# A change to a kernel

A Trainium2 kernel in Tile. Each change is traced through the code before it is run; then its result is given, and at the end why.

## The inputs

From the reference program:

~~~python
D_MODEL = 2048
BATCH = 1
SEQ = 256
DEPTH = 1
HEAD_DIM_A = 64
HQ_A = 16
HKV_A = 4
GQA_GROUP = HQ_A // HKV_A
WINDOW = 128
ROPE_THETA = 10000.0
H_B = 4
DK_B = D_MODEL // 2 // H_B
DV_B = D_MODEL // H_B
GK_RANK = 16
GK_NORMALIZER = 16.0
CHUNK = 64
D_FF = ((8 * D_MODEL // 3 + 255) // 256) * 256
CONV_WIDTH = 3
EPS = 1e-6
Q_A = HQ_A * HEAD_DIM_A
KV_A = HKV_A * HEAD_DIM_A
QK_B = H_B * DK_B
V_B = H_B * DV_B
SPLIT_SIZES = (Q_A, KV_A, KV_A, QK_B, QK_B, V_B, GK_RANK, V_B, D_MODEL, D_MODEL)
IN_COLS = sum(SPLIT_SIZES)
kernel_name = "hybrid_swa_gla_convffn_block"
_drawn_inputs = setup_inputs
def setup_inputs(seed: int = 0) -> dict:
    key = jax.random.key(seed)
    ks = jax.random.split(key, 24)
    def nrm(k, shape, scale):
        return jax.random.normal(k, shape, jnp.float32) * scale
    L, D = DEPTH, D_MODEL
    return {
        "x": nrm(ks[0], (BATCH, SEQ, D), 1.0),
        "c": nrm(ks[1], (BATCH, D), 1.0),
        "positions": jnp.broadcast_to(jnp.arange(SEQ, dtype=jnp.int32), (BATCH, SEQ)),
        "w_mod": nrm(ks[2], (L, D, 6 * D), 0.5 * D ** -0.5),
        "b_mod": nrm(ks[3], (L, 6 * D), 0.02),
        "mix_norm_pre": 1.0 + nrm(ks[4], (L, D), 0.02),
        "mix_norm_post": 1.0 + nrm(ks[5], (L, D), 0.02),
        "w_in": nrm(ks[6], (L, D, IN_COLS), D ** -0.5),
        "attn_sinks": nrm(ks[7], (L, HQ_A), 0.5),
        "w_gk_up": nrm(ks[8], (L, GK_RANK, QK_B), GK_RANK ** -0.5),
        "b_gk": nrm(ks[9], (L, QK_B), 0.1),
        "gla_norm": 1.0 + nrm(ks[10], (L, DV_B), 0.02),
        "w_branch_attn": nrm(ks[11], (L, Q_A, D), Q_A ** -0.5),
        "w_branch_gla": nrm(ks[12], (L, V_B, D), V_B ** -0.5),
        "w_out": nrm(ks[13], (L, D, D), D ** -0.5),
        "ffn_norm_pre": 1.0 + nrm(ks[14], (L, D), 0.02),
        "ffn_norm_post": 1.0 + nrm(ks[15], (L, D), 0.02),
        "w_up": nrm(ks[16], (L, D, 2 * D_FF), D ** -0.5),
        "conv_w": nrm(ks[17], (L, CONV_WIDTH, 2 * D_FF), CONV_WIDTH ** -0.5),
        "conv_b": nrm(ks[18], (L, 2 * D_FF), 0.02),
        "w_down": nrm(ks[19], (L, D_FF, D), D_FF ** -0.5),
    }
def setup_inputs(seed=0):
    import zlib
    import numpy as np
    out = dict(_drawn_inputs(seed))
    spreads = {}
    factors = {'mix_norm_pre': 5.344,
     'mix_norm_post': 8.0,
     'attn_sinks': 200.0,
     'b_gk': 4.575,
     'gla_norm': 8.0,
     'ffn_norm_pre': 20.514,
     'ffn_norm_post': 93.373,
     'conv_b': 22.205}
    for name, (base, spread) in spreads.items():
        noise = np.random.default_rng([zlib.crc32(name.encode()), seed]).standard_normal(out[name].shape)
        drawn = base * np.exp(spread * noise) if base else spread * noise
        out[name] = jnp.asarray(drawn.astype(out[name].dtype))
    for name, factor in factors.items():
        out[name] = (out[name] * factor).astype(out[name].dtype)
    return out
~~~

## The kernel

This version passes the check below. Parts that the changes do not touch are left out, as marked.

~~~python
from contextlib import ExitStack
import numpy as np
import concourse.bass as bass
import concourse.tile as tile
from concourse import mybir
from concourse._compat import with_exitstack
F32 = mybir.dt.float32
F32R = mybir.dt.float32r
I32 = mybir.dt.int32
AF = mybir.ActivationFunctionType
ALU = mybir.AluOpType
AX = mybir.AxisListType
ET = mybir.EngineType
P = 128
D = 2048
KC = D // P
TOK = 256
EPS = 1e-6
NFF = 44
NG = 22
HW = 1024
C_ID, C_INV, C_MASK, C_SCAN = 0, 128, 160, 416
C_END = 672
V_BMOD, V_PRE1, V_POST1, V_PRE2, V_POST2, V_BGK, V_SINK = 0, 96, 112, 128, 144, 160, 168
V_END = 184
W_GN, W_CW, W_CB = 0, 512, 512 + 264
W_END = 512 + 352
@with_exitstack
def block_kernel(ctx: ExitStack, tc: tile.TileContext, x, cvec, pos, idn, cst, vec, vec2, gmask,
# ... lines 30 to 32 left out
    const = ctx.enter_context(tc.tile_pool(name="const", bufs=1))
    big = ctx.enter_context(tc.tile_pool(name="big", bufs=1))
    rawp = ctx.enter_context(tc.tile_pool(name="rawp", bufs=6))
    hip = ctx.enter_context(tc.tile_pool(name="hip", bufs=3))
    lop = ctx.enter_context(tc.tile_pool(name="lop", bufs=3))
    tmp = ctx.enter_context(tc.tile_pool(name="tmp", bufs=6))
    sgp = ctx.enter_context(tc.tile_pool(name="sgp", bufs=3))
    vbp = ctx.enter_context(tc.tile_pool(name="vbp", bufs=2))
    sm = ctx.enter_context(tc.tile_pool(name="sm", bufs=4))
    psp = ctx.enter_context(tc.tile_pool(name="psp", bufs=1, space=bass.MemoryType.PSUM))
    def bank(i):
        return psp.tile([P, 512], F32, name=f"ps{i}", tag=f"b{i}")
    def region(tag, shape, name, dt=F32):
        return big.tile(shape, dt, name=name, tag=tag)
    def t2k():
        return tmp.tile([P, 512], F32, name="t2k", tag="t2k")
    def small(n, tag):
        return sm.tile([P, n], F32, name=tag, tag=tag)
    S = {}
    ident = const.tile([P, P], F32, name="ident")
    nc.sync.dma_start(out=ident, in_=idn)
    ccol = const.tile([P, KC], F32, name="ccol")
# ... lines 55 to 59 left out
    vc = const.tile([P, V_END], F32, name="vc")
    nc.sync.dma_start(out=vc, in_=vec)
    posi = const.tile([P, 2], I32, name="posi")
    cs = const.tile([P, C_END - P], F32, name="cs")
    vc2 = const.tile([P, W_END], F32, name="vc2")
    gm = const.tile([P, P], I32, name="gm")
    sqj = const.tile([P, 512], mybir.dt.bfloat16, name="sqj")
    def late_consts():
        nc.sync.dma_start(out=vc2[:, W_CW:], in_=vec2[:, W_CW:])
        nc.sync.dma_start(out=cs, in_=cst[:, P:])
        nc.sync.dma_start(out=gm, in_=gmask)
        nc.sync.dma_start(out=posi, in_=pos)
    def cc(o, n):
        return cs[:, o - P:o - P + n]
    onec = const.tile([P, 1], F32, name="onec")
    nc.gpsimd.memset(onec, 1.0)
    modc = const.tile([P, 96], F32, name="modc")
    acol = const.tile([P, 32], F32, name="acol")
    gcol = const.tile([P, 32], F32, name="gcol")
    mhalf = const.tile([P, 4], F32, name="mhalf")
    nc.gpsimd.memset(mhalf, -0.5)
    hx = region("H", [P, KC, 2, TOK], "h", F32R)
    h_hi, h_lo = hx[:, :, 0], hx[:, :, 1]
    def rstd_of(ss, n, denom):
        ms = small(n, f"ms{n}")
        nc.vector.tensor_scalar(out=ms, in0=ss, scalar1=1.0 / denom, scalar2=EPS, op0=ALU.mult, op1=ALU.add)
        rs = small(n, f"rs{n}")
        nc.gpsimd.tensor_tensor(rs, ms, mhalf[:, :n], op=ALU.pow)
        return rs
    def diag_of(rs):
        dg = sgp.tile([P, P], F32, name="diag", tag="diag", bufs=2)
        nc.vector.tensor_scalar(out=dg, in0=ident, scalar1=rs, scalar2=None, op0=ALU.mult)
        return dg
# ... lines 93 to 100 left out
        def c_diag(n):
            dg = t2k()
            for j in range(4):
                nc.vector.tensor_scalar(out=dg[:, j * P:(j + 1) * P], in0=ident, scalar1=ccol[:, 4 * n + j:4 * n + j + 1],
                                        scalar2=None, op0=ALU.mult)
            ps = bank(n)
            nc.tensor.matmul(out=ps, lhsT=ones[:, :P], rhs=dg, start=True, stop=True)
            return ps
        def c_copy(n, ps):
            nc.scalar.copy(cact[:, n * 512:(n + 1) * 512], ps)
        def sums(t):
            ssx = small(2, "ssx")
            nc.vector.scalar_tensor_tensor(out=junk[:, t, :HW], in0=xh[:, t, :HW], scalar=1.0, in1=xh[:, t, :HW],
                                           op0=ALU.mult, op1=ALU.mult, accum_out=ssx[:, 0:1])
            nc.scalar.activation(junk[:, t, HW:], xh[:, t, HW:], AF.Square, accum_out=ssx[:, 1:2])
            return ssx
        def scale(ssx):
            ssy = small(1, "ssy")
            nc.vector.tensor_tensor(ssy, ssx[:, 0:1], ssx[:, 1:2], op=ALU.add)
            return diag_of(rstd_of(ssy, 1, float(D)))
# ... lines 121 to 139 left out
    items = []
    def mod_item(idx, post=None):
        items.append(dict(kind="mod", src=wM[idx], n=D, idx=idx, post=post))
    def bias_item(c):
        items.append(dict(kind="bias", src=wS[c], n=D, c=c))
    def w_item(src, n, mm, side=1, hold=None):
        items.append(dict(kind="w", src=src, n=n, mm=mm, side=side, hold=hold))
    def mod_proc(it, half, raw):
# ... lines 148 to 159 left out
    def bias_proc(it, half, raw):
        c = it["c"]
        sh = modc[:, c:c + 1]
        if c == 0 and half == 0:
            S["E"] = region("E", [P, 2, D], "bias_v")
        acc = S["E"][:, 0, half * HW:(half + 1) * HW]
        if c == 0:
            nc.vector.tensor_scalar(out=acc, in0=raw, scalar1=sh, scalar2=None, op0=ALU.mult)
        else:
            nc.vector.scalar_tensor_tensor(out=acc, in0=raw, scalar=sh, in1=acc, op0=ALU.mult, op1=ALU.add)
        if c == KC - 1 and half:
            side.append(bias_side())
    def load(it, half):
        w = min(it["n"], HW)
        raw = rawp.tile([P, HW], F32, name="raw", tag="raw")
        it["raw", half] = raw[:, :w]
        nc.sync.dma_start(out=raw[:, :w], in_=it["src"][:, half * HW:half * HW + w])
    def prep(it, half):
        raw = it.pop(("raw", half))
# ... lines 179 to 187 left out
        else:
            hi = hip.tile([P, HW], F32R, name="hi", tag="hi")
            lo = lop.tile([P, HW], F32R, name="lo", tag="lo")
# ... lines 191 to 196 left out
    side = []
    at_bufs = []
    def side_step(n=1):
        for _ in range(n):
            while side:
                try:
                    next(side[0])
                    break
                except StopIteration:
                    side.pop(0)
    def mm3(o, lh, ll, rh, rl, start, stop):
        nc.tensor.matmul(out=o, lhsT=lh, rhs=rh, start=start, stop=False)
        nc.tensor.matmul(out=o, lhsT=lh, rhs=rl, start=False, stop=False)
        nc.tensor.matmul(out=o, lhsT=ll, rhs=rh, start=False, stop=stop)
    def split_to(hi_ap, lo_ap, src_ap):
        nc.scalar.copy(hi_ap, src_ap)
        nc.vector.tensor_tensor(lo_ap, src_ap, hi_ap.bitcast(F32), op=ALU.subtract)
    def outer_mm(c, n_all, x_of, evac, split=False, mid=None):
        def one(c, t, n, hi, lo):
            xh_, xl_ = x_of()
            i = 4 * t + n
            if c == 0:
                S["acc", i] = bank(i)
            ns = slice((n % 2) * 512, (n % 2 + 1) * 512)
            ts = slice(t * P, (t + 1) * P)
            mm3(S["acc", i], xh_(c)[:, ts], xl_(c)[:, ts], hi[:, ns], lo[:, ns], c == 0, c == n_all - 1)
            if c == n_all - 1:
                evac(t, n, S["acc", i])
        def go(it, half, hi, lo):
            if not split or c < n_all - 3:
                for n in (2 * half, 2 * half + 1):
                    for t in range(2):
                        one(c, t, n, hi, lo)
                return
            for n in (2 * half, 2 * half + 1):
                one(c, 0, n, hi, lo)
            S["held", c, half] = (hi, lo)
            if c == n_all - 1 and half == 1:
                cs_ = range(n_all - 3, n_all)
                for c_, n in [(c_, n) for c_ in cs_ for n in range(4)] if mid else [(c_, n) for n in range(4) for c_ in cs_]:
                    if n == 2 and c_ == n_all - 1 and mid:
                        mid()
                    one(c_, 1, n, *S["held", c_, n // 2])
        return go
    def half_mm(bi, half, hi, lo, x2, nk):
        if half == 0:
            S["hb"] = bank(bi)
        ps = S["hb"]
        for j in range(8):
            c = half * 8 + j
            fs = slice(j * P, (j + 1) * P)
            a = (ps, hi[:, fs], x2[:, c].rearrange("p s t -> p (s t)"))
            b = (ps[:, :TOK], lo[:, fs], x2[:, c, 0])
            for o, w, m in ((a, b) if c < nk - 1 else (b, a)):
                nc.tensor.matmul(out=o, lhsT=w, rhs=m, start=c == 0 and o is ps, stop=c == nk - 1 and o is ps)
        return ps if (half + 1) * 8 == nk else None
    def halves(o, ps, scale=1.0):
        nc.scalar.activation(o, ps[:, TOK:], AF.Copy, scale=scale)
        nc.vector.scalar_tensor_tensor(out=o, in0=ps[:, :TOK], scalar=scale, in1=o, op0=ALU.mult, op1=ALU.add)
        return o
    def make_h1(c):
        def go():
            a = acol[:, c:c + 1]
            nc.vector.scalar_tensor_tensor(out=a, in0=modc[:, 16 + c:17 + c], scalar=1.0,
                                           in1=vc[:, V_PRE1 + c:V_PRE1 + c + 1], op0=ALU.add, op1=ALU.mult)
            nc.scalar.activation(h_hi[:, c], xnT[:, c], AF.Copy, scale=a)
            nc.vector.scalar_tensor_tensor(out=h_lo[:, c], in0=xnT[:, c], scalar=a, in1=h_hi[:, c].bitcast(F32),
                                           op0=ALU.mult, op1=ALU.subtract)
        return go
    def make_h2(c):
        def go():
            ht = t2k()[:, :TOK]
            nc.scalar.activation(ht, xnT[:, c], AF.Identity, scale=acol[:, c:c + 1], bias=modc[:, c:c + 1])
            split_to(h_hi[:, c], h_lo[:, c], ht)
        return go
    def h_of():
        return lambda c: h_hi[:, c], lambda c: h_lo[:, c]
    def evac_1(t, n, ps):
        if t == 0 and n == 0:
            S["C"] = region("C", [P, 4096], "qkv")
            S["qkv"] = S["C"][:, 0:3072].rearrange("p (t n) -> p t n", t=2)
            S["vb", 3] = vbp.tile([P, 2, 512], F32, name="vb", tag="vb")
        dst = S["vb", 3][:, t] if n == 3 else S["qkv"][:, t, n * 512:(n + 1) * 512]
        if t == 0:
            nc.scalar.copy(dst, ps)
        else:
            nc.vector.tensor_copy(dst, ps)
    for c in range(KC):
        mod_item(16 + c, post=make_h1(c))
        w_item(wS[c], D, outer_mm(c, KC, h_of, evac_1), side=0)
    def evac_2(t, n, ps):
        if t == 0 and n == 0:
            S["gs"] = region("A", [P, 2, D], "gs")
        g = S["gs"][:, t, n * 512:(n + 1) * 512]
        nc.scalar.activation(g, ps, AF.Silu)
        nc.vector.tensor_tensor(g, g, vc2[:, W_GN:W_GN + 512], op=ALU.mult)
    for c in range(KC):
        mod_item(c, post=make_h2(c))
        w_item(wOG[c], D, outer_mm(c, KC, h_of, evac_2), side=0)
        if c == 12:
            items[-1]["start"] = lambda: nc.sync.dma_start(out=vc2[:, :W_CW], in_=vec2[:, :W_CW])
    cos2 = const.tile([P, 2, 64], F32, name="cos2")
    sin2 = const.tile([P, 2, 64], F32, name="sin2")
    def rope_tables():
        posf = small(2, "posf")
        nc.vector.tensor_copy(posf, posi)
        tb = t2k()
        ang, kk, r = (tb[:, i * 64:(i + 1) * 64] for i in range(3))
# ... lines 305 to 307 left out
        MAGIC = 12582912.0
# ... lines 309 to 314 left out
        src = ang
# ... lines 316 to 318 left out
        PI = 3.1415925
# ... lines 320 to 327 left out
        nc.vector.tensor_scalar(out=sin2[:, :, 0:32], in0=sin2[:, :, 32:64], scalar1=-1.0, scalar2=None,
                                op0=ALU.mult)
    def gk_mm(it, half, hi, lo):
        ps = bank(0)
        for c in range(KC):
            nc.tensor.matmul(out=ps[:32], lhsT=hi[:, c * 32:(c + 1) * 32], rhs=hx[:, c].rearrange("p s t -> p (s t)"),
                             start=c == 0, stop=c == KC - 1)
        S["bsc"] = bf1[:, 0]
        halves(S["bsc"][:32, 8], ps[:32])
# ... lines 337 to 369 left out
    def qk_mm(f, n):
        def go(it, half, hi, lo):
            if n == 0 and half == 0:
                S["qkb"] = bf1[:, 1]
            ps = half_mm(1 - n % 2, half, hi, lo, hx, KC)
            if ps is None:
                return
            halves(S["qkb"][:, f], ps, 0.0625 if f < 8 else 1.0)
            if n % 4 == 3:
                side.append(gla_scores(n // 4))
        return go
    bias_q = list(range(KC))
    rest = list(range(32, 48)) + list(range(64, 80)) + list(range(48, 64))
    def extra(k=1):
        for _ in range(k):
            if bias_q:
                bias_item(bias_q.pop(0))
            elif rest:
                mod_item(rest.pop(0))
    w_item(wGK, 256, gk_mm, side=0)
# ... lines 390 to 402 left out
    def make_at():
        for i in range(4):
            if i < 2:
                a = S["C"][:, 3072 + 384 * i:3456 + 384 * i].rearrange("p (a b) -> p a b", a=3)
            else:
                a = const.tile([P, 3, P], F32, name=f"at{i}")
            nc.gpsimd.memset(a, 0.0)
            at_bufs.append(a)
# ... lines 411 to 416 left out
        def v4(a):
            return a.rearrange("p (f n c) -> p f n c", f=2, c=64)
        def v3(a):
            return a.rearrange("p (f t) -> p f t", f=2)
# ... lines 421 to 456 left out
        at = at_bufs[h]
# ... lines 458 to 474 left out
    def gla_out(h):
        at = at_bufs[h]
        vb = S["vb", h]
        gs = S["gs"]
        on = []
        ss = small(2, "ssg")
        pss = []
        for t in range(2):
# ... lines 483 to 490 left out
            nc.scalar.activation(o, ps, AF.Square, accum_out=ss[:, t:t + 1])
            on.append(o)
        rs = rstd_of(ss, 2, 512.0)
        for t in range(2):
            nc.vector.scalar_tensor_tensor(out=on[t], in0=pss[t], scalar=rs[:, t:t + 1],
                                           in1=gs[:, t, h * 512:(h + 1) * 512], op0=ALU.mult, op1=ALU.mult)
        yield
        if "ob" not in S:
            S["ob"] = region("BF", [P, 16, 2, TOK], "ob", F32R)
        ob_hi, ob_lo = S["ob"][:, :, 0], S["ob"][:, :, 1]
        for t in range(2):
            pt = bank(6 + t)
            for j in range(4):
                nc.tensor.transpose(pt[:, j * P:(j + 1) * P], on[t][:, j * P:(j + 1) * P], ident)
            split_to(ob_hi[:, 4 * h:4 * h + 4, t * P:(t + 1) * P], ob_lo[:, 4 * h:4 * h + 4, t * P:(t + 1) * P],
                     pt.rearrange("p (j t) -> p j t", t=P))
        S["outs"] = S.get("outs", 0) + 1
        yield
    def drain_outs():
        while S.get("outs", 0) < 4:
            side_step()
    def blk_mm(bi, u):
        def go(it, half, hi, lo):
            if u == 0 and half == 0:
                S["bacc"] = [bank(2 - 2 * (bi % 2)), bank(3 - 2 * (bi % 2))]
            acc = S["bacc"]
            for t in range(2):
                ts = slice(t * P, (t + 1) * P)
                for kk in range(2):
                    c = u * 4 + half * 2 + kk
                    ns = slice(kk * 512, (kk + 1) * 512)
                    mm3(acc[t], h_hi[:, c, ts], h_lo[:, c, ts], hi[:, ns], lo[:, ns], c == 0, c == KC - 1)
            if u < 3 or half == 0:
                return
            if bi == 0:
                v = vbp.tile([P, 2, 512], F32, name="vb", tag="vb")
            else:
                v = S["E"][:, 1, (bi - 1) * 1024:bi * 1024].rearrange("p (t e) -> p t e", t=2)
            S["vb", bi] = v
            for t in range(2):
                nc.scalar.copy(v[:, t], acc[t])
            side.append(gla_out(bi))
            if bi == 2:
                side.append(attn_side())
        return go
    for bi in range(3):
        for u in range(4):
            w_item(wV[bi, u], D, blk_mm(bi, u))
            if u != 1 or bi == 2:
                extra()
    def bias_side():
        on = t2k()[:, :P]
        nc.gpsimd.memset(on, 1.0)
        onr = sgp.tile([P, P], F32R, name="ones", tag="diag", bufs=2)
        nc.scalar.copy(onr, on)
        for pair in ((3, 0), (1, 2)):
            parts = []
            for n in pair:
                hl = [tmp.tile([P, 512], F32R, name="bias_s", tag="t2k") for _ in range(2)]
                split_to(hl[0], hl[1], S["E"][:, 0, n * 512:(n + 1) * 512])
                parts.append(hl)
            yield
            for n, hl in zip(pair, parts):
                ps = bank(4 + n)
                for i in range(2):
                    nc.tensor.matmul(out=ps, lhsT=onr, rhs=hl[i], start=i == 0, stop=i == 1)
                for t in range(2):
                    dst = S["vb", 3][:, t] if n == 3 else S["qkv"][:, t, n * 512:(n + 1) * 512]
                    nc.vector.tensor_tensor(dst, ps, dst, op=ALU.add)
        yield
        yield from gla_out(3)
    def attn_side():
        qkv = S["qkv"]
        S["E2"] = region("E", [P, 4096], "tT")
        tT = S["E2"][:, 0:2560].rearrange("p (c t) -> p c t", t=TOK)
        oa = region("A", [P, 8, 2, TOK], "oa", F32R)
        oa_hi, oa_lo = oa[:, :, 0], oa[:, :, 1]
        S["oa"] = oa
        amask = cc(C_MASK, 256)
        for t in range(2):
            for n in range(3):
                w = 512 if n < 2 else 256
                nh = w // 64
                rw = qkv[:, t, n * 512:n * 512 + w].rearrange("p (h d) -> p h d", d=64)
                s3 = t2k()[:, :w].rearrange("p (h d) -> p h d", d=64)
                cb = cos2[:, t].unsqueeze(1).to_broadcast([P, nh, 64])
                sa = sin2[:, t, 0:32].unsqueeze(1).to_broadcast([P, nh, 32])
                sb = sin2[:, t, 32:64].unsqueeze(1).to_broadcast([P, nh, 32])
                nc.vector.tensor_tensor(s3[:, :, 0:32], rw[:, :, 32:64], sa, op=ALU.mult)
                nc.vector.tensor_tensor(s3[:, :, 32:64], rw[:, :, 0:32], sb, op=ALU.mult)
                nc.vector.tensor_tensor(rw, rw, cb, op=ALU.mult)
                nc.vector.tensor_tensor(rw, rw, s3, op=ALU.add)
            yield
        yield
        for t in range(2):
            for q, (c0, n) in enumerate(((0, 4), (4, 4), (8, 2))):
                pt = bank((6, 7, 2)[q])
                for j in range(n):
                    nc.tensor.transpose(pt[:, j * P:(j + 1) * P], qkv[:, t, (c0 + j) * P:(c0 + j + 1) * P], ident)
                nc.scalar.copy(tT[:, c0:c0 + n, t * P:(t + 1) * P],
                               pt[:, :n * P].rearrange("p (c t) -> p c t", t=P))
            yield
        def scores(g, t):
            gp, par = g // 2, g % 2
            b0 = 64 * par
            nb = t + 1
            nk = P * nb
            hn = 4 // nb
            sc = [t2k() for _ in range(nb)]
            mx = small(4, "mx")
            sk = vc[:, V_SINK + g * 4:V_SINK + g * 4 + 4]
            for u in range(nb):
                ps = bank(2 + u)
                for j in range(hn):
                    jj = u * hn + j
                    nc.tensor.matmul(out=ps[:, j * nk:(j + 1) * nk],
                                     lhsT=tT[b0:b0 + 64, gp * 4 + jj, t * P:(t + 1) * P],
                                     rhs=tT[b0:b0 + 64, 8 + gp, 0:nk], start=True, stop=True)
                for j in range(hn):
                    jj = u * hn + j
                    nc.vector.tensor_tensor_reduce(sc[u][:, j * nk:(j + 1) * nk], ps[:, j * nk:(j + 1) * nk],
                                                   amask[:, 256 - nk:256], 0.125, sk[:, jj:jj + 1], ALU.add, ALU.max,
                                                   mx[:, jj:jj + 1])
            nm = small(4, "nm")
            es = small(4, "es")
            dn = small(4, "dn")
            nc.vector.tensor_scalar(out=nm, in0=mx, scalar1=-1.0, scalar2=None, op0=ALU.mult)
            nc.vector.tensor_tensor(es, sk, mx, op=ALU.subtract)
            nc.scalar.activation(es, es, AF.Exp)
            for jj in range(4):
                sl = sc[jj // hn][:, (jj % hn) * nk:(jj % hn + 1) * nk]
                nc.scalar.activation(sl, sl, AF.Exp, bias=nm[:, jj:jj + 1], accum_out=dn[:, jj:jj + 1])
            nc.vector.tensor_tensor(dn, dn, es, op=ALU.add)
            nc.vector.reciprocal(dn, dn)
            for jj in range(4):
                sl = sc[jj // hn][:, (jj % hn) * nk:(jj % hn + 1) * nk]
                nc.scalar.activation(sl, sl, AF.Copy, scale=dn[:, jj:jj + 1])
            return sc
        def ptrans(g, t, sc):
            nb = t + 1
            nk = P * nb
            hn = 4 // nb
            res = []
            for kb in range(nb):
                ps = bank(4 + kb)
                for jj in range(4):
                    u, j = jj // hn, jj % hn
                    nc.tensor.transpose(ps[:, jj * P:(jj + 1) * P],
                                        sc[u][:, j * nk + kb * P:j * nk + (kb + 1) * P], ident)
                pT = t2k()
                nc.scalar.copy(pT, ps)
                res.append(pT)
            return res
        def pv(g, t, pT):
            gp, par = g // 2, g % 2
            b0 = 64 * par
            nb = t + 1
            ps = bank(6 + (g * 2 + t) % 2)
            for kb in range(nb):
                nc.tensor.matmul(out=ps[b0:b0 + 64, :], lhsT=qkv[:, kb, 1280 + g * 64:1280 + (g + 1) * 64],
                                 rhs=pT[kb], start=(kb == 0), stop=(kb == nb - 1))
            ha = oa_hi[b0:b0 + 64, gp * 4:(gp + 1) * 4, t * P:(t + 1) * P]
            la = oa_lo[b0:b0 + 64, gp * 4:(gp + 1) * 4, t * P:(t + 1) * P]
            split_to(ha, la, ps[b0:b0 + 64, :].rearrange("p (j t) -> p j t", t=P))
        order = [(g, t) for g in range(4) for t in range(2)]
        sc_q, pt_q = [], []
        for s in range(len(order) + 2):
            if s >= 2:
                pv(*pt_q.pop(0))
            if 1 <= s <= len(order):
                g, t, sc = sc_q.pop(0)
                pt_q.append((g, t, ptrans(g, t, sc)))
            if s < len(order):
                g, t = order[s]
                sc_q.append((g, t, scores(g, t)))
            yield
            yield
    def gate_mm(f, br, bi):
        def go(it, half, hi, lo):
            ps = half_mm(bi, half, hi, lo, hx, KC)
            if ps is None:
                return
            sg = sgp.tile([P, TOK], F32, name="sg", tag="sg")
            nc.scalar.activation(sg, halves(sg, ps), AF.Sigmoid)
            S["sg", br, f] = sg
        return go
    def tb(f):
        if f < 8:
            if ("tb", f // 4) not in S:
                S["tb", f // 4] = vbp.tile([P, 4, TOK], F32, name="tb", tag="vb")
            return S["tb", f // 4][:, f % 4]
        t_, o_ = (S["C"], 3072 + (f - 8) * TOK) if f < 12 else (S["E2"], 2560 + (f - 12) * TOK)
        return t_[:, o_:o_ + TOK]
    def ob_mm(f, bi):
        def go(it, half, hi, lo):
            ps = half_mm(bi, half, hi, lo, S["ob"], KC)
            if ps is None:
                return
            o = halves(tb(f), ps)
            nc.vector.tensor_tensor(o, o, S.pop(("sg", 1, f)), op=ALU.mult)
        return go
    def oa_mm(f, bi):
        def go(it, half, hi, lo):
            ps = half_mm(bi, half, hi, lo, S["oa"], 8)
            if f == 0:
                mg = region("BF", [P, 2, 16, TOK], "mg", F32R)
                S["mgd"] = mg[:, 0], mg[:, 1]
            sg = S.pop(("sg", 0, f))
            sa = halves(sgp.tile([P, TOK], F32, name="sa", tag="sg"), ps)
            nc.vector.tensor_tensor(sg, sa, sg, op=ALU.mult)
            nc.vector.tensor_tensor(sg, sg, tb(f), op=ALU.add)
            split_to(S["mgd"][0][:, f], S["mgd"][1][:, f], sg)
        return go
    seq = [("g", 0), ("g", 1)]
    for f in range(16):
        seq += ([("g", f + 2)] if f < 14 else []) + [("o", f)]
    for u, (kind, f) in enumerate(seq):
        if kind == "g":
            w_item(wGB[f], D, gate_mm(f, 1, u % 2), side=2 if u == 1 else 1)
        else:
            w_item(wBB[f], D, ob_mm(f, u % 2))
            if f == 0:
                items[-1]["start"] = drain_outs
        if u >= 3 and u % 4:
            extra()
    for f in range(16):
        w_item(wGA[f], D, gate_mm(f, 0, (2 * f) % 4))
        if f == 10:
            items[-1]["start"] = lambda: side.append(resid_side())
        w_item(wBA[f], 1024, oa_mm(f, (2 * f + 1) % 4))
        extra()
    def bcast_row(key, cols, banks):
        on = t2k()[:, :P]
        nc.gpsimd.memset(on, 1.0)
        onr = sgp.tile([P, P], F32R, name="ones", tag="diag", bufs=2)
        nc.scalar.copy(onr, on)
        sp = small(32, "sp")
        hc, lc = sp[:, :16].bitcast(F32R), sp[:, 16:].bitcast(F32R)
        split_to(hc, lc, cols)
        for n in range(4):
            if n % 2 == 0:
                S[key, n // 2] = vbp.tile([P, 1024], F32, name="row", tag="vb")
            ps = bank(banks[n % len(banks)])
            dgs = []
            for part in (0, 16):
                dg = tmp.tile([P, 512], F32R, name="dgr", tag="t2k")
                nc.vector.tensor_tensor(dg.rearrange("p (c q) -> p c q", q=P), ident.unsqueeze(1).to_broadcast([P, 4, P]),
                                        sp[:, part + 4 * n:part + 4 * n + 4].unsqueeze(2).to_broadcast([P, 4, P]),
                                        op=ALU.mult)
                dgs.append(dg)
            yield
            for i, dg in enumerate(dgs):
                nc.tensor.matmul(out=ps, lhsT=onr, rhs=dg, start=i == 0, stop=i == 1)
            nc.scalar.copy(S[key, n // 2][:, (n % 2) * 512:(n % 2 + 1) * 512], ps)
    def row(key, n):
        return S[key, n // 2][:, (n % 2) * 512:(n % 2 + 1) * 512]
    def resid_side():
        nc.vector.tensor_tensor(gcol[:, 0:16], modc[:, 32:48], vc[:, V_POST1:V_POST1 + 16], op=ALU.mult)
        yield from bcast_row("g1r", gcol[:, 0:16], (4, 5, 6, 7))
        yield
    def load_x():
        S["xr"] = region("E", [P, 2, D], "xr")
        for t in range(2):
            nc.sync.dma_start(out=S["xr"][:, t], in_=x[t])
    def g2_side():
        nc.vector.tensor_tensor(gcol[:, 16:32], modc[:, 80:96], vc[:, V_POST2:V_POST2 + 16], op=ALU.mult)
        yield from bcast_row("g2r", gcol[:, 16:32], (4, 5, 6, 7))
        yield
    def rstd4(ss):
        jk, ms, rs = small(4, "r4j"), small(1, "r4m"), small(1, "r4r")
        nc.vector.tensor_scalar(out=jk, in0=ss, scalar1=1.0 / D, scalar2=EPS, op0=ALU.mult, op1=ALU.add, accum_out=ms)
        nc.gpsimd.tensor_tensor(rs, ms, mhalf[:, :1], op=ALU.pow)
        return rs
    def evac_out(t, n, ps):
        if n == 0:
            if t == 0:
                S["x1"] = region("A", [P, 2, D], "x1")
            S["ss4"] = small(4, "ss4")
            S["yg"] = []
        nc.scalar.activation(sqj, ps, AF.Square, accum_out=S["ss4"][:, n:n + 1])
        yg = t2k()
        nc.vector.tensor_tensor(yg, ps, row("g1r", n), op=ALU.mult)
        S["yg"].append(yg)
        if n < 3:
            return
# ... lines 776 to 781 left out
        for n in range(4):
            ns = slice(n * 512, (n + 1) * 512)
            nc.vector.scalar_tensor_tensor(out=x1[:, ns], in0=S["yg"][n], scalar=rs, in1=xr[:, ns], op0=ALU.mult,
                                           op1=ALU.add)
            nc.scalar.activation(sqj, x1[:, ns], AF.Square, accum_out=ss[:, n:n + 1])
        if t == 1:
            h2_lo_(0, 2)
# ... lines 789 to 796 left out
    def h2_first():
        nc.vector.scalar_tensor_tensor(out=acol[:, 16:32], in0=modc[:, 64:80], scalar=1.0,
                                       in1=vc[:, V_PRE2:V_PRE2 + 16], op0=ALU.add, op1=ALU.mult)
        S["h2x"] = region("H", [P, KC, 2, TOK], "h2", F32R)
        S["h2"] = S["h2x"][:, :, 0], S["h2x"][:, :, 1]
        for n in range(4):
            h2_mm(0, n)
        for n in range(2):
            h2_act(0, n)
            h2_hi(0, n)
            h2_lo_(0, n)
    def h2_second():
        wm = bank(7)
        for _ in range(40):
            nc.tensor.matmul(out=wm[:, :TOK], lhsT=S["mgd"][0][:, 0, :P], rhs=S["mgd"][0][:, 0], start=True, stop=True)
        for n in range(4):
            h2_mm(1, n)
        for n in range(4):
            h2_act(1, n)
            h2_hi(1, n)
            h2_lo_(1, n)
    def h2_mm(t, n):
        pt = bank(4 * t + n)
        S["h2p", t, n] = pt
        for j in range(4):
            c = 4 * n + j
            nc.tensor.matmul(out=pt[:, j * P:(j + 1) * P], lhsT=S["x1"][:, t, c * P:(c + 1) * P], rhs=S["dg", t],
                             start=True, stop=True)
    def h2_act(t, n):
        ht = t2k()
        S["h2t", t, n] = ht
        pt = S["h2p", t, n]
        for j in range(3):
            c = 4 * n + j
            nc.scalar.activation(ht[:, j * P:(j + 1) * P], pt[:, j * P:(j + 1) * P], AF.Identity,
                                 scale=acol[:, 16 + c:17 + c], bias=modc[:, 48 + c:49 + c])
    def h2_hi(t, n):
        ht, pt = S["h2t", t, n], S["h2p", t, n]
        c = 4 * n + 3
        nc.vector.tensor_scalar(out=ht[:, 3 * P:], in0=pt[:, 3 * P:], scalar1=acol[:, 16 + c:17 + c],
                                scalar2=modc[:, 48 + c:49 + c], op0=ALU.mult, op1=ALU.add)
        nc.vector.tensor_copy(S["h2"][0][:, 4 * n:4 * n + 4, t * P:(t + 1) * P],
                              ht.rearrange("p (j t) -> p j t", t=P))
    def h2_lo_(t, n):
        hv = S["h2"][0][:, 4 * n:4 * n + 4, t * P:(t + 1) * P]
        nc.vector.tensor_tensor(S["h2"][1][:, 4 * n:4 * n + 4, t * P:(t + 1) * P],
                                S["h2t", t, n].rearrange("p (j t) -> p j t", t=P), hv.bitcast(F32), op=ALU.subtract)
    def mg_of():
        return lambda c: S["mgd"][0][:, c], lambda c: S["mgd"][1][:, c]
    for c in range(KC):
        w_item(wO[c], D, outer_mm(c, KC, mg_of, evac_out, True, h2_first),
               hold={KC - 3: ("H", True, 0), KC - 2: ("C", True, 0)}.get(c))
        items[-1]["wo"] = c
        if c == 2:
            items[-1]["start"] = load_x
        if c in (0, 1, 2, 4, 5, 6, 8, 10, 12):
            extra()
    assert not rest and not bias_q
    act = {}
    def act_hi(i):
        return act["a"][:, i] if i < 16 else act["c"][:, i - 16]
    def act_lo(i):
        return act["b"][:, i] if i < 16 else act["c"][:, 8 + i - 16]
    def up_mm(i, part, gi):
        def go(it, half, hi, lo):
            if part == 0 and gi == 0 and half == 0:
                ab = region("BF", [P, 2, 16, TOK], "act_ab", F32R)
                act["a"], act["b"] = ab[:, 0], ab[:, 1]
                act["c"] = region("E", [P, 16, TOK], "act_c", F32R)
            ps = half_mm(2 * (gi % 2) + part, half, hi, lo, S["h2x"], KC)
            if ps is None:
                return
            if part == 0:
                S["z"] = t2k()
            z = S["z"][:, part * TOK:(part + 1) * TOK]
            f = part * NFF + i
            w0, w1, w2 = (vc2[:, W_CW + k * 88 + f:W_CW + k * 88 + f + 1] for k in range(3))
            u = halves(sgp.tile([P, TOK], F32, name="u", tag="sg"), ps)
            nc.scalar.activation(z, u, AF.Identity, scale=w2, bias=vc2[:, W_CB + f:W_CB + f + 1])
            nc.vector.scalar_tensor_tensor(out=z[:, 1:], in0=u[:, 0:TOK - 1], scalar=w1, in1=z[:, 1:],
                                           op0=ALU.mult, op1=ALU.add)
            nc.vector.scalar_tensor_tensor(out=z[:, 2:], in0=u[:, 0:TOK - 2], scalar=w0, in1=z[:, 2:],
                                           op0=ALU.mult, op1=ALU.add)
            if part == 0:
                nc.scalar.activation(z, z, AF.Silu)
            else:
                zg = S["z"][:, 0:TOK]
                nc.vector.tensor_tensor(z, z, zg, op=ALU.mult)
                split_to(act_hi(gi), act_lo(gi), z)
        return go
    def evac_y1(t, n, ps):
        if t == 0 and n == 0:
            S["y1"] = region("C", [P, 2, D], "y1")
        dst = S["y1"][:, t, n * 512:(n + 1) * 512]
        if t:
            nc.vector.tensor_copy(dst, ps)
        else:
            nc.scalar.copy(dst, ps)
    def evac_y2(t, n, ps):
# ... lines 896 to 899 left out
        def gate(m):
            yg = t2k()
            (nc.gpsimd if m < 2 + t else nc.vector).tensor_tensor(yg, y1[:, m * 512:(m + 1) * 512], row("g2r", m),
                                                                  op=ALU.mult)
            S["yg"].append(yg)
        ns = slice(n * 512, (n + 1) * 512)
        nc.vector.tensor_tensor(y1[:, ns], ps, y1[:, ns], op=ALU.add)
        nc.scalar.activation(sqj, y1[:, ns], AF.Square, accum_out=S["ss4"][:, n:n + 1])
        gate(n)
        if n < 3:
            return
        rs = rstd4(S["ss4"])
        for n in range(4):
            ns = slice(n * 512, (n + 1) * 512)
            y = y1[:, ns]
            nc.vector.scalar_tensor_tensor(out=y, in0=S["yg"][n], scalar=rs, in1=S["x1"][:, t, ns], op0=ALU.mult,
                                           op1=ALU.add)
            nc.sync.dma_start(out=out[t * P:(t + 1) * P, ns], in_=y)
    g2m = list(range(80, 96))
    for grp in range(2):
        for gi in range(NG):
            i = grp * NG + gi
            w_item(wU[i], D, up_mm(i, 0, gi))
            if grp == 0 and gi == 0:
                items[-1]["start"] = h2_second
                items[-1]["up0"] = True
            if grp == 1 and gi == 2:
                items[-1]["start"] = lambda: side.append(g2_side())
            w_item(wU[NFF + i], D, up_mm(i, 1, gi))
        for gi in range(NG):
            w_item(wD[grp * NG + gi], D, outer_mm(gi, NG, lambda: (act_hi, act_lo), evac_y2 if grp else evac_y1, bool(grp)),
                   hold={NG - 3: ("H", True, 0), NG - 2: ("H", False, 4)}.get(gi) if grp else None)
            if grp == 0 and gi % 4:
                mod_item(g2m.pop(0))
    assert not g2m
    LD, PR = 6, 3
    parts = []
    for k, it in enumerate(items):
        nh = -(-it["n"] // HW)
        parts += [(it, hf, hf == nh - 1) for hf in range(nh)]
    n = len(parts)
    loaded = 0
    late = []
    S["prep_up"] = lambda: prep(*late.pop(0)[:2])
    for q in range(n + PR):
        if q >= PR:
            it, hf, last = parts[q - PR]
            if hf == 0 and "start" in it:
                it["start"]()
            if it["kind"] == "w":
                it["mm"](it, hf, *it.pop(("w", hf)))
                if last:
                    side_step(it["side"])
        if q < n:
            while loaded < min(q + LD, n):
                load(*parts[loaded][:2])
                loaded += 1
            if q >= PR and it.get("wo") == KC - 1:
                late.append(parts[q])
            else:
                prep(*parts[q][:2])
        if q >= PR and "up0" in it and hf == 0:
            for pt in late:
                prep(*pt[:2])
    assert not side
def _pack_a(w):
    k, f = w.shape
    return np.ascontiguousarray(w.reshape(k // P, P, f // P, P).transpose(2, 1, 0, 3)).reshape(f // P, P, k)
def _arrays(inp):
    g = {k: np.asarray(v) for k, v in inp.items()}
    f32 = np.float32
    w_in = g["w_in"][0]
    a = {}
    a["x"] = np.ascontiguousarray(g["x"][0].reshape(2, P, D))
    a["cvec"] = np.ascontiguousarray(g["c"].reshape(KC, P).T)
    a["pos"] = np.ascontiguousarray(g["positions"][0].reshape(2, P).T)
    cst = np.zeros((P, C_END), f32)
    cst[:, C_ID:C_ID + P] = np.eye(P, dtype=f32)
    cst[:, C_INV:C_INV + 32] = (10000.0 ** (-np.arange(0, 64, 2, dtype=np.float64) / 64)).astype(f32)
    i = np.arange(P)[:, None]
    j = np.arange(2 * P)[None]
    dist = P + i - j
    cst[:, C_MASK:C_MASK + 256] = np.where((dist >= 0) & (dist < P), 0.0, -1e30)
    cst[:, C_SCAN:C_SCAN + TOK] = (np.arange(TOK) % 64 != 0)
    a["cst"] = cst
    a["idn"] = np.ascontiguousarray(cst[:, C_ID:C_ID + P])
    def cols(v):
        return v.reshape(-1, P).T
    a["vec"] = np.ascontiguousarray(np.concatenate(
        [cols(g["b_mod"][0]), cols(g["mix_norm_pre"][0]), cols(g["mix_norm_post"][0]), cols(g["ffn_norm_pre"][0]),
         cols(g["ffn_norm_post"][0]), cols(g["b_gk"][0]), np.broadcast_to(g["attn_sinks"][0], (P, 16))], axis=1))
    a["vec2"] = np.ascontiguousarray(np.concatenate(
        [np.broadcast_to(g["gla_norm"][0], (P, 512))] + [cols(g["conv_w"][0][k]) for k in range(3)]
        + [cols(g["conv_b"][0])], axis=1))
    jj, ii = np.arange(P)[:, None], np.arange(P)[None]
    a["gmask"] = ((jj <= ii) & (jj // 64 == ii // 64)).astype(np.int32)
    a["wgkup"] = np.ascontiguousarray(g["w_gk_up"][0].reshape(16, 2, 512).transpose(1, 0, 2))
    a["wM"] = np.ascontiguousarray(g["w_mod"][0].T).reshape(96, P, D)
    heads = [(2 * gp + par) * 4 + jj for gp in range(2) for jj in range(4) for par in range(2)]
    qcols = np.concatenate([np.arange(h * 64, h * 64 + 64) for h in heads])
    scols = np.concatenate([qcols, np.arange(1024, 1536), np.arange(5120, 5632)])
    a["wS"] = np.ascontiguousarray(w_in[:, scols]).reshape(16, P, D)
    a["wGK"] = np.ascontiguousarray(w_in[:, 5632:5648].reshape(16, P, 16).transpose(1, 0, 2)).reshape(P, 256)
    a["wQK"] = _pack_a(w_in[:, 1536:3584])
    a["wV"] = np.stack([w_in[:, o:o + 512].reshape(4, 4, P, 512).transpose(0, 2, 1, 3).reshape(4, P, D)
                        for o in (3584, 4096, 4608)])
    a["wOG"] = np.ascontiguousarray(w_in[:, 5648:7696]).reshape(16, P, D)
    a["wGA"] = _pack_a(w_in[:, 7696:9744])
    a["wGB"] = _pack_a(w_in[:, 9744:11792])
    a["wBA"] = _pack_a(g["w_branch_attn"][0][qcols])
    a["wBB"] = _pack_a(g["w_branch_gla"][0])
    a["wO"] = np.ascontiguousarray(g["w_out"][0]).reshape(16, P, D)
    a["wU"] = _pack_a(g["w_up"][0])
    a["wD"] = np.ascontiguousarray(g["w_down"][0]).reshape(NFF, P, D)
    return a
_ORDER = ["x", "cvec", "pos", "idn", "cst", "vec", "vec2", "gmask", "wgkup", "wM", "wS", "wOG", "wGK", "wQK", "wV",
          "wGA", "wGB", "wBA", "wBB", "wO", "wU", "wD"]
def kernel(**inputs):
    import concourse.bacc as _bacc
    from concourse.bass_utils import run_bass_kernel_spmd as _run
    nc = _bacc.Bacc("TRN2", target_bir_lowering=False, num_devices=1)
    arrs = _arrays(inputs)
    arrays, args = {}, []
    for name in _ORDER:
        v = arrs[name]
        arrays[f"in_{name}_dram"] = v
        args.append(nc.dram_tensor(f"in_{name}_dram", v.shape, mybir.dt.from_np(v.dtype), kind="ExternalInput").ap())
    o = nc.dram_tensor("out_0_dram", (TOK, D), F32, kind="ExternalOutput").ap()
    with tile.TileContext(nc) as tc:
        block_kernel(tc, *args, o)
    r = _run(nc, [arrays], core_ids=[0])
    return r.results[0]["out_0_dram"].reshape(1, TOK, D)
~~~

## The check

Each version is built for the chip and then run in the instruction-level simulator with its race detector on. The run must end, and the outputs must be finite and agree with the reference within bounds. A version can fail by a data race, a semaphore race, a deadlock, NaN or inf, wrong values, a read of memory that it has not written, or a refusal by the build. The simulator fills memory that was never written with NaN and refuses most reads of bytes that still belong to an earlier tile. Tile gives a tile its slot at its first write; tiles of one tag take their slots in the order in which the code first writes them, while other ready work may be reordered; a deadlock over slots is found when the kernel is built.

## Change 1, to the kernel above

~~~diff
--- before.py
+++ after.py
@@ -665,60 +665,77 @@
                 sc_q.append((g, t, scores(g, t)))
             yield
             yield
-    def gate_mm(f, br, bi):
+    def tok_mm(x_of, u, nk, banks, evac):
         def go(it, half, hi, lo):
-            ps = half_mm(bi, half, hi, lo, hx, KC)
-            if ps is None:
-                return
-            sg = sgp.tile([P, TOK], F32, name="sg", tag="sg")
-            nc.scalar.activation(sg, halves(sg, ps), AF.Sigmoid)
-            S["sg", br, f] = sg
+            if u == 0 and half == 0:
+                S["tacc"] = [bank(i) for i in banks]
+            xh_, xl_ = x_of()
+            for t in range(2):
+                ts = slice(t * P, (t + 1) * P)
+                for kk in range(2):
+                    c = u * 4 + half * 2 + kk
+                    ns = slice(kk * 512, (kk + 1) * 512)
+                    mm3(S["tacc"][t], xh_(c)[:, ts], xl_(c)[:, ts], hi[:, ns], lo[:, ns], c == 0, c == nk - 1)
+                if c == nk - 1:
+                    evac(t, S["tacc"][t])
         return go
-    def tb(f):
-        if f < 8:
-            if ("tb", f // 4) not in S:
-                S["tb", f // 4] = vbp.tile([P, 4, TOK], F32, name="tb", tag="vb")
-            return S["tb", f // 4][:, f % 4]
-        t_, o_ = (S["C"], 3072 + (f - 8) * TOK) if f < 12 else (S["E2"], 2560 + (f - 12) * TOK)
-        return t_[:, o_:o_ + TOK]
-    def ob_mm(f, bi):
-        def go(it, half, hi, lo):
-            ps = half_mm(bi, half, hi, lo, S["ob"], KC)
-            if ps is None:
-                return
-            o = halves(tb(f), ps)
-            nc.vector.tensor_tensor(o, o, S.pop(("sg", 1, f)), op=ALU.mult)
+    def tb(n):
+        if ("tb", n) not in S:
+            if n in (1, 2):
+                S["tb", n] = vbp.tile([P, 2, 512], F32, name="tb", tag="vb")
+            else:
+                S["tb", n] = (S["C"][:, 3072:4096] if n == 0 else S["E2"][:, 2560:3584]).rearrange("p (t e) -> p t e", t=2)
+        return S["tb", n]
+    def gb_evac(n):
+        return lambda t, ps: nc.scalar.activation(tb(n)[:, t], ps, AF.Sigmoid)
+    def ob_evac(n):
+        return lambda t, ps: nc.vector.tensor_tensor(tb(n)[:, t], ps, tb(n)[:, t], op=ALU.mult)
+    def ga_evac(n):
+        def go(t, ps):
+            S["sg", t] = t2k()
+            nc.scalar.activation(S["sg", t], ps, AF.Sigmoid)
         return go
-    def oa_mm(f, bi):
-        def go(it, half, hi, lo):
-            ps = half_mm(bi, half, hi, lo, S["oa"], 8)
-            if f == 0:
+    def oa_evac(n):
+        def go(t, ps):
+            if n == 0 and t == 0:
                 mg = region("BF", [P, 2, 16, TOK], "mg", F32R)
                 S["mgd"] = mg[:, 0], mg[:, 1]
-            sg = S.pop(("sg", 0, f))
-            sa = halves(sgp.tile([P, TOK], F32, name="sa", tag="sg"), ps)
-            nc.vector.tensor_tensor(sg, sa, sg, op=ALU.mult)
-            nc.vector.tensor_tensor(sg, sg, tb(f), op=ALU.add)
-            split_to(S["mgd"][0][:, f], S["mgd"][1][:, f], sg)
+            sg = S["sg", t]
+            nc.vector.tensor_tensor(sg, ps, sg, op=ALU.mult)
+            nc.vector.tensor_tensor(sg, sg, tb(n)[:, t], op=ALU.add)
+            side.append(mg_side(n, t, sg))
         return go
-    seq = [("g", 0), ("g", 1)]
-    for f in range(16):
-        seq += ([("g", f + 2)] if f < 14 else []) + [("o", f)]
-    for u, (kind, f) in enumerate(seq):
-        if kind == "g":
-            w_item(wGB[f], D, gate_mm(f, 1, u % 2), side=2 if u == 1 else 1)
-        else:
-            w_item(wBB[f], D, ob_mm(f, u % 2))
-            if f == 0:
-                items[-1]["start"] = drain_outs
-        if u >= 3 and u % 4:
-            extra()
-    for f in range(16):
-        w_item(wGA[f], D, gate_mm(f, 0, (2 * f) % 4))
-        if f == 10:
-            items[-1]["start"] = lambda: side.append(resid_side())
-        w_item(wBA[f], 1024, oa_mm(f, (2 * f + 1) % 4))
-        extra()
+    def mg_side(n, t, sg):
+        pt = bank(4 + t)
+        for j in range(4):
+            nc.tensor.transpose(pt[:, j * P:(j + 1) * P], sg[:, j * P:(j + 1) * P], ident)
+        hl = [m[:, 4 * n:4 * n + 4, t * P:(t + 1) * P] for m in S["mgd"]]
+        split_to(*hl, pt.rearrange("p (j t) -> p j t", t=P))
+        yield
+    def ob_of():
+        return lambda c: S["ob"][:, c, 0], lambda c: S["ob"][:, c, 1]
+    def oa_of():
+        return lambda c: S["oa"][:, c, 0], lambda c: S["oa"][:, c, 1]
+    k = 0
+    for n in range(4):
+        for u in range(8):
+            if u < 4:
+                w_item(wGB[n, u], D, tok_mm(h_of, u, KC, (0, 1), gb_evac(n)), side=2 if k == 1 else 1)
+            else:
+                w_item(wBB[n, u - 4], D, tok_mm(ob_of, u - 4, KC, (0, 1), ob_evac(n)))
+                if k == 4:
+                    items[-1]["start"] = drain_outs
+            if k >= 3 and k % 4:
+                extra()
+            k += 1
+    for n in range(4):
+        for u in range(6):
+            if u < 4:
+                w_item(wGA[n, u], D, tok_mm(h_of, u, KC, (0, 1), ga_evac(n)), side=2 if u < 2 else 1)
+            else:
+                w_item(wBA[n, u - 4], D, tok_mm(oa_of, u - 4, 8, (2, 3), oa_evac(n)))
+            if u < 4:
+                extra()
     def bcast_row(key, cols, banks):
         on = t2k()[:, :P]
         nc.gpsimd.memset(on, 1.0)
@@ -746,7 +763,7 @@
         return S[key, n // 2][:, (n % 2) * 512:(n % 2 + 1) * 512]
     def resid_side():
         nc.vector.tensor_tensor(gcol[:, 0:16], modc[:, 32:48], vc[:, V_POST1:V_POST1 + 16], op=ALU.mult)
-        yield from bcast_row("g1r", gcol[:, 0:16], (4, 5, 6, 7))
+        yield from bcast_row("g1r", gcol[:, 0:16], (6, 7))
         yield
     def load_x():
         S["xr"] = region("E", [P, 2, D], "xr")
@@ -847,6 +864,8 @@
         w_item(wO[c], D, outer_mm(c, KC, mg_of, evac_out, True, h2_first),
                hold={KC - 3: ("H", True, 0), KC - 2: ("C", True, 0)}.get(c))
         items[-1]["wo"] = c
+        if c == 1:
+            items[-1]["start"] = lambda: side.append(resid_side())
         if c == 2:
             items[-1]["start"] = load_x
         if c in (0, 1, 2, 4, 5, 6, 8, 10, 12):
@@ -947,6 +966,7 @@
             if hf == 0 and "start" in it:
                 it["start"]()
             if it["kind"] == "w":
+                if last: print(q, it["src"].tensor.name if hasattr(it["src"],"tensor") else "", len(side), [g.__name__ for g in side], flush=True)
                 it["mm"](it, hf, *it.pop(("w", hf)))
                 if last:
                     side_step(it["side"])
@@ -965,6 +985,10 @@
 def _pack_a(w):
     k, f = w.shape
     return np.ascontiguousarray(w.reshape(k // P, P, f // P, P).transpose(2, 1, 0, 3)).reshape(f // P, P, k)
+def _pack_b(w):
+    k, f = w.shape
+    return np.ascontiguousarray(w.reshape(k // 512, 4, P, f // 512, 512).transpose(3, 0, 2, 1, 4)).reshape(
+        f // 512, k // 512, P, D)
 def _arrays(inp):
     g = {k: np.asarray(v) for k, v in inp.items()}
     f32 = np.float32
@@ -1001,13 +1025,12 @@
     a["wS"] = np.ascontiguousarray(w_in[:, scols]).reshape(16, P, D)
     a["wGK"] = np.ascontiguousarray(w_in[:, 5632:5648].reshape(16, P, 16).transpose(1, 0, 2)).reshape(P, 256)
     a["wQK"] = _pack_a(w_in[:, 1536:3584])
-    a["wV"] = np.stack([w_in[:, o:o + 512].reshape(4, 4, P, 512).transpose(0, 2, 1, 3).reshape(4, P, D)
-                        for o in (3584, 4096, 4608)])
+    a["wV"] = _pack_b(w_in[:, 3584:5120])
     a["wOG"] = np.ascontiguousarray(w_in[:, 5648:7696]).reshape(16, P, D)
-    a["wGA"] = _pack_a(w_in[:, 7696:9744])
-    a["wGB"] = _pack_a(w_in[:, 9744:11792])
-    a["wBA"] = _pack_a(g["w_branch_attn"][0][qcols])
-    a["wBB"] = _pack_a(g["w_branch_gla"][0])
+    a["wGA"] = _pack_b(w_in[:, 7696:9744])
+    a["wGB"] = _pack_b(w_in[:, 9744:11792])
+    a["wBA"] = _pack_b(g["w_branch_attn"][0][qcols])
+    a["wBB"] = _pack_b(g["w_branch_gla"][0])
     a["wO"] = np.ascontiguousarray(g["w_out"][0]).reshape(16, P, D)
     a["wU"] = _pack_a(g["w_up"][0])
     a["wD"] = np.ascontiguousarray(g["w_down"][0]).reshape(NFF, P, D)
~~~

### Trace

1. Hunks in order.
 - `gate_mm`/`ob_mm`/`oa_mm` give way to `tok_mm`, which holds two banks over several items: (0,1) for wGB/wBB/wGA, (2,3) for wBA.
 - `tb(n)` uses S["C"][:, 3072:4096], two `vb` tiles, and S["E2"][:, 2560:3584].
 - `ga_evac` parks the sigmoid in `t2k` tiles. `oa_evac` queues `mg_side` generators, which use bank 4+t and write `mgd`.
 - The item loops become 32 + 24 items.
 - `resid_side` uses banks (6,7) and is queued at wO c == 1 instead of wGA f == 10.
 - A `print` is added to the driver.
 - `_pack_b` repacks wV, wGA, wGB, wBA and wBB.

2. Packing. For w_in[:, 3584:5120], reshape(4, 4, P, 3, 512).transpose(3, 0, 2, 1, 4) gives [3, 4, P, (4, 512)], the same layout as the old `np.stack`. wGA and wGB become [4, 4, P, 2048]; wBA with k = 1024 becomes [4, 2, P, 2048]. In `tok_mm`, c = 4u + 2·half + kk and ns = kk·512 pick contraction chunk c. For wBA, u-4 = 1, half = 1, kk = 1 gives c = 7 = nk-1, so `evac` fires there. Layout and indices agree.

3. Extras. First loop: k = 3, then 4..31 without multiples of 4 (21), 22 in all. Second loop: 16. The old loops gave 22 + 16. `assert not rest and not bias_q` therefore still holds.

4. Does tb(0) overwrite `at_bufs[0]` and `at_bufs[1]` (C columns 3072 to 3840) before gla_out(0) and gla_out(1) read them? The sigmoid is at k = 3, one item before `drain_outs` at k = 4. gla_out(1) is queued at the eighth wV item. Before the k = 3 evacuation come 1 + 4 steps from wV and 1 + 2 + 1 from k = 0..2, nine in all. The printed yields of gla_out(1) are two, and a bias_side ahead of it would add five. That fits if no backlog exists, but gla_scores and part of gla_out are left out, so this is likely closed rather than proved.

5. `vb` slots. vb 3 and vb 0 are last read by gla_out(3) and gla_out(0), both issued by `drain_outs`; tb(1) and tb(2) are first written at k = 11 and k = 19. The two g1r rows follow, after oa_evac(2) has read tb(2). tb(3) sits above `tT`, which ends at 2560, and E2 is made long before k = 27. These slots close.

6. Is attn_side finished before wBA reads S["oa"]? Its yields are 2 + 1 + 2 + 20 = 25. From k = 4 to k = 31 there are 28 steps, and wGA n = 0 adds 2+2+1+1. It is issued in full first. Its banks are 2..7, disjoint from the held 0 and 1, and banks 2, 3 are taken by wBA only afterwards.

7. Operands. `ob_evac` and `oa_evac` each read one PSUM tensor on VectorE, within the Trainium skill's PSUM limit of one tensor input from there. In `mg_side` the transposes are F32 into F32 PSUM, and `split_to` reads PSUM and writes SBUF. These are legal.

8. When do the mg_side generators run? For n = 0, wBA u = 5 queues two; its own step runs t = 0, and the next wGA item has side=2, which runs t = 1. Same for n = 1 and n = 2. For n = 3, the last wBA item queues mg_side(3,0) and mg_side(3,1), and its single `side_step(it["side"])` issues only the first. The second is issued at the next item, wO c = 0, and there `it["mm"](...)` precedes `side_step`.

9. What does wO c = 0 hold by then? `outer_mm` with split=True has `if not split or c < n_all - 3`, true for c = 0, so both t run for n = 0..3. `one` does `S["acc", i] = bank(i)` with i = 4t + n, which is 0..7: every PSUM bank, each tag with bufs=1. These accumulate until c = 15.

10. mg_side(3,1) now calls `bank(5)`. Its first transpose needs tag b5's only slot, held by acc 5 (t = 1, n = 1). acc 5 is released only after evac_out reads it, following the c = 15 matmuls. Those for t = 1 at c = 12..15 read `mgd[:, 12:16, 128:256]`, exactly what mg_side(3,1) writes through `split_to(*hl, ...)`. The transpose waits for acc 5's release; acc 5's last matmuls wait for the split; the split waits for the transpose. The cycle is closed. Reordering other ready PE work cannot break it, since acc 5's first write precedes the new tile's in code order.

11. resid_side under the same view. It is queued at wO c = 1; the step that reaches `ps = bank(banks[n % 2])` asks for bank 6 while acc 6 (t = 1, n = 2) holds it. acc 6 is released only after `nc.vector.tensor_tensor(yg, ps, row("g1r", n), ...)`, which is printed in evac_out and reads row n = 2. That row is copied from a later bank(6) tile. This is a second cycle, independent of the first. Before the change, resid_side was queued at wGA f = 10, ahead of the eight accumulators, so banks 4..7 were free.

12. Does `mid` (h2_first) release anything earlier? It is called only at c = 15, after t = 0 has been evacuated, and it takes banks 0..3. Banks 5 and 6 belong to t = 1 and remain held.

13. The `print` uses `hasattr` as a guard and touches no instruction. `it["start"]` on wO c == 1 collides with no other start: c == 2 keeps `load_x`.

14. Weighing: packing, counts, `vb` slots and attention timing hold. The open point of step 4 would give wrong values, but only in a kernel that runs. The bank 5 cycle, with the bank 6 cycle behind it, exists on every schedule and is met while slots are assigned. The forecast is a deadlock over PSUM slots, found at build.

Verdict before the run: it deadlocks (chance of passing: 3 in 100).

### Result

The version deadlocked.

~~~text
DeadlockException: Deadlock detected!
Tile ps5_6473 (needed by I-6474, InstMatmult from kernel.py::711) is waiting for a slot of tag 'b5' of pool 'psp' (bufs=1); all of that tag's slots are held by ps5_6449.
Tile hi_6546 (needed by I-6548, InstTensorCopy from kernel.py::212) is waiting for a slot of tag 'hi' (without tag= or offset=, a tile's tag is its name) of pool 'hip' (bufs=3); all of that tag's slots are held by hi_6482, hi_6488, hi_6540.
Tile dgr_6648 (needed by I-6649, InstTensorTensor from kernel.py::754) is waiting for a slot of tag 't2k' of pool 'tmp' (bufs=6); all of that tag's slots are held by dgr_6534, dgr_6536, dgr_6589, dgr_6591, dgr_6646, t2k_6334.
Tile raw_6605 (needed by I-6606, InstDMACopy from kernel.py::176) is waiting for a slot of tag 'raw' (without tag= or offset=, a tile's tag is its name) of pool 'rawp' (bufs=6); all of that tag's slots are held by raw_6480, raw_6508, raw_6538, raw_6544, raw_6550, raw_6599.
If the tiles on a line above must be live at the same time, raise bufs= for their tag or give some of them another tag.
  line 1051, in kernel: with tile.TileContext(nc) as tc:
~~~

## Trying a fix

Steps 8 to 10 found this: ps5_6473 is the bank(5) tile of mg_side(3,1), ps5_6449 is accumulator 5 of wO. Step 11's bank 6 cycle needs mending too. Both generators must be issued before wO. Step 4's open overwrite calls for an earlier drain_outs.

~~~diff
--- before.py
+++ after.py
@@ -724,6 +724,6 @@
             else:
                 w_item(wBB[n, u - 4], D, tok_mm(ob_of, u - 4, KC, (0, 1), ob_evac(n)))
-                if k == 4:
-                    items[-1]["start"] = drain_outs
+            if k == 3:
+                items[-1]["start"] = drain_outs
             if k >= 3 and k % 4:
                 extra()
@@ -733,6 +733,8 @@
             if u < 4:
                 w_item(wGA[n, u], D, tok_mm(h_of, u, KC, (0, 1), ga_evac(n)), side=2 if u < 2 else 1)
+                if n == 3 and u == 0:
+                    items[-1]["start"] = lambda: side.append(resid_side())
             else:
-                w_item(wBA[n, u - 4], D, tok_mm(oa_of, u - 4, 8, (2, 3), oa_evac(n)))
+                w_item(wBA[n, u - 4], D, tok_mm(oa_of, u - 4, 8, (2, 3), oa_evac(n)), side=2 if u == 5 else 1)
             if u < 4:
                 extra()
@@ -865,6 +867,4 @@
                hold={KC - 3: ("H", True, 0), KC - 2: ("C", True, 0)}.get(c))
         items[-1]["wo"] = c
-        if c == 1:
-            items[-1]["start"] = lambda: side.append(resid_side())
         if c == 2:
             items[-1]["start"] = load_x
~~~

resid_side needs five steps; wGA n = 3 offers six, after oa_evac(1) and oa_evac(2) have read the two vb tiles its rows replace. The last wBA item then issues both mg_side generators, so banks 4 to 7 are free before wO. drain_outs at k = 3 puts gla_out(1) before the sigmoid into C; gla_out then runs while banks 0 and 1 are held, and its left-out banks likely avoid them. A hidden second fault is the main doubt. Chance of passing: 83 in 100.

The patched version passed the check.

The pass shows that neither bank cycle is left; the patched version was not run on a chip. The patch cures the fault and keeps the change. "Both generators must be issued before wO" is too strong for `resid_side`: half 0 of wO c = 0 takes only banks 0, 4, 1 and 5, and banks 6 and 7 are first taken in half 1. Moving `drain_outs` guessed at left-out lines; untested alone, it is not proven necessary.

## Why change 1 failed

With `bufs=1`, a new tile on a bank waits until the old one has been used, written or read, for the last time. So work issued behind an accumulator on its bank must not feed that accumulator or its evacuation. The rule comes from `psp` and the message. Before the change, `oa_mm` split into mgd at once, without PSUM transposes in a side queue, and `resid_side` was queued at wGA f = 10.

On a chip. The build stops while the instructions are being ordered, so no program exists and nothing reaches a chip.

The trace in hindsight. The forecast was right, by the real cause; steps 8 to 10 decided it. One detail of step 12 is false: at c = 15 `mid` is called at n = 2 of t = 1, after acc 4 and acc 5 have been evacuated, so of banks 5 and 6 only bank 6 is still held there. The verdict does not rest on it, because acc 5 never reaches its last matmuls.

Step 11's second cycle, on bank 6, is absent from the message and was not run alone; the printed code supports it, and the patched version avoids it by queuing `resid_side` at wGA n = 3. Step 4 rested on left-out lines of gla_scores and gla_out and on an assumed empty backlog. The runs settle nothing about it: the first build stopped, and the patched version calls `drain_outs` at k = 3, before the sigmoid in question.

To carry over. When PSUM work is deferred to a side queue, count the steps left before a loop opens accumulators on the banks which that work needs; a generator issued after that must not need a held bank whose accumulator, or its evacuation, still reads the generator's output.
